# A change to a kernel

A Trainium2 kernel in raw Bass. Each change is traced through the code before it is run; then its result is given, and at the end why.

## The inputs

From the reference program:

~~~python
D_MODEL = 1024
BATCH = 1
SEQ = 512
DEPTH = 2
HEAD_DIM = 64
H_A = D_MODEL // HEAD_DIM
KV_A = 4
G_A = H_A // KV_A
WINDOW_A = 128
BLOCK_A = 128
H_B = D_MODEL // HEAD_DIM
DILATED_GROUPS = ((128, 1), (512, 4), (2048, 16))
N_GROUPS_B = len(DILATED_GROUPS)
BLOCK_B = 64
D_FF = -(-8 * D_MODEL // (3 * 256)) * 256
RMS_EPS = 1e-6
NEG = -1e30
DEPTH_2 = 1
CTX_LEN = 256
GRID_W = 64
H_M = 8
D_HM = 64
W_M = H_M * D_HM
H_R = 8
D_HR = 64
W_R = H_R * D_HR
MIX_W = W_M + W_R
W_LORA = 64
A_LORA = 64
G_LORA = 128
CONV_K = 3
CONV_CH = 2 * W_M + 3 * W_R
SECTION_WIDTHS = (W_M, W_M, W_R, W_R, W_R, W_M, W_M, 4 * H_M, W_LORA, W_LORA, A_LORA, G_LORA)
IN_COLS = sum(SECTION_WIDTHS)
SPLIT_POINTS = tuple(int(v) for v in np.cumsum(SECTION_WIDTHS)[:-1])
CHUNK = 64
N_GROUPS = 4
E_PER_GROUP = 8
N_EXPERTS = N_GROUPS * E_PER_GROUP
TOP_K_IN_GROUP = 2
D_EXPERT = 512
MOE_BLOCK = 256
ALPHA = (2.0 * DEPTH_2) ** 0.25
BETA = (8.0 * DEPTH_2) ** -0.25
DECAY_SCALE = math.exp(-0.5)
def setup_inputs(seed=0):
    out = dict(first_inputs(seed))
    for name, value in second_inputs(seed + 1).items():
        if name != "x":
            out[name + "_2"] = value
    return out
def setup_inputs(seed=0):
    import zlib
    import numpy as np
    out = dict(_drawn_inputs(seed))
    spreads = {}
    factors = {'norm_mix': 3.337,
     'sink_a': 21.344,
     'ctx_2': 3.955,
     'c_ctx_2': 3.542,
     'm_bias_i_2': 14.157,
     'm_bias_f_2': 2.698,
     'm_norm_w_2': 4.641,
     'r_kk_2': 138.409,
     'r_ka_2': 3.158,
     'r_norm_w_2': 4.119,
     'r_norm_b_2': 19.394,
     'ln2_b_2': 2.823,
     'rt_g_b_2': 19.681,
     'rt_e_b_2': 14.563}
    for name, (base, spread) in spreads.items():
        noise = np.random.default_rng([zlib.crc32(name.encode()), seed]).standard_normal(out[name].shape)
        drawn = base * np.exp(spread * noise) if base else spread * noise
        out[name] = jnp.asarray(drawn.astype(out[name].dtype))
    for name, factor in factors.items():
        out[name] = (out[name] * factor).astype(out[name].dtype)
    return out
~~~

## The kernel

This version passes the check below. Parts that the changes do not touch are left out, as marked.

~~~python
from contextlib import ExitStack
import numpy as np
import concourse.bass as bass
from concourse import mybir
F32 = mybir.dt.float32
F32R = mybir.dt.float32r
U32 = mybir.dt.uint32
FLAG = mybir.dt.bfloat16
ALU = mybir.AluOpType
ACT = mybir.ActivationFunctionType
AX = mybir.AxisListType
P = 128
# ... lines 13 to 15 left out
TT = T // P
DH = 64
# ... lines 18 to 36 left out
        self.at, self.split, self.whole_units = 0, 0, 0
# ... lines 38 to 91 left out
def over(eng, count, step, body, least=2):
# ... lines 93 to 103 left out
class Core:
    def __init__(self, nc):
        self.nc, self.retired = nc, []
    def semaphores(self, name, names):
        fresh = [self.nc.alloc_semaphore(f"{name}_{n}") for n in names]
# ... lines 109 to 112 left out
class Normed:
    NAMES = ("h_hi_ready", "h_lo_ready", "summed", "mean_ready", "root_ready", "rstd_ready", "turned", "columns_ready")
    def __init__(self, ctx, nc, c, x, h, gain, name, columns=0, fresh=False):
        self.c, self.x, self.h, self.gain, self.columns, self.fresh = c, x, h, gain, columns, fresh
        self.squares = ctx.enter_context(nc.sbuf_tensor(f"{name}_squares", [P, 2, T], F32)) if fresh else None
# ... lines 118 to 173 left out
class Squares:
    NAMES = ("squared", "added_up")
# ... lines 176 to 190 left out
def ffn_stage(nc, c, w, h, x, gain, name, next_gain=None, ahead=1, rows=()):
    with ExitStack() as ctx:
        def sb(n, shape, dt=F32):
            return ctx.enter_context(nc.sbuf_tensor(f"{name}_{n}", shape, dt))
        hidden = sb("hidden_hi", [P, FC, T], F32R), sb("hidden_lo", [P, FC, T], F32R)
        silu, whole = sb("silu", [P, 2, T]), sb("whole", [P, 2, T])
        normed, squares_of = Normed(ctx, nc, c, x, h, gain, name), sb("squares", [P, 2, T])
# ... lines 198 to 201 left out
        sq = Squares(c, x, squares_of, (squares, added_up))
# ... lines 203 to 315 left out
class ContextNorm:
    NAMES = ("ctx_summed", "ctx_mean_ready", "ctx_centered", "ctx_squared", "ctx_square_summed", "ctx_var_ready", "ctx_root_ready",
# ... lines 318 to 374 left out
def out_stage(nc, c, w, o, parts, x, name, kept=None, context=None):
    BANKS = 7 if context else 8
    with ExitStack() as ctx:
        chunk_done, added, o_hi_ready, o_ready, x_back, squared, added_up, *more = c.semaphores(
            name, ("chunk_done", "added", "o_hi_ready", "o_ready", "x_back", "squared", "added_up") + (ContextNorm.NAMES if context else ()))
        sq = Squares(c, x, ctx.enter_context(nc.sbuf_tensor(f"{name}_squares", [P, 2, T], F32)), (squared, added_up))
# ... lines 381 to 462 left out
def project_a_stage(nc, c, w, h, x, x_of, ident, gain, q, k_, v, scale, constants):
    KVC = 2
    bank = c.bank
    with ExitStack() as ctx:
        normed = Normed(ctx, nc, c, x, h, gain, "proj_a", columns=1, fresh=True)
        fresh = c.semaphores("proj_a", normed.names() + ("chunk_done", "copied", "v_done", "v_copied", "scale_loaded",
# ... lines 469 to 554 left out
class Modulation:
    NAMES = ("cleared", "spread_ready", "pick_ready", "rows_turned", "strips_added", "mod_ready", "mod1_ready")
    def __init__(self, ctx, nc, c, w, cond, bias, mod, mod1):
        def sb(n, shape):
            return ctx.enter_context(nc.sbuf_tensor(f"ada_{n}", shape, F32))
# ... lines 560 to 603 left out
def attention_stage(nc, c, w, items, name, sink, project=None, modulation=None):
# ... lines 605 to 608 left out
    SB = LAG + 1
    HALVES = range(2)
    with ExitStack() as ctx:
        def sb(n, shape):
            return ctx.enter_context(nc.sbuf_tensor(f"{name}_{n}", shape, F32))
# ... lines 614 to 886 left out
        normed = Normed(ctx, nc, c, x, h, gain, "v_b", columns=2)
# ... lines 888 to 955 left out
DM = 512
MC = DM // P
NH = 8
CTX = 256
TA = CTX + T
TAT = TA // P
# ... lines 962 to 965 left out
LN_EPS = 1e-6
# ... lines 967 to 978 left out
class Entry:
    NAMES = ("zeroed", "mean_ready", "floor_ready", "power_ready", "power_root_ready", "x_scale_ready", "centered", "squared", "square_summed",
# ... lines 981 to 983 left out
        self.z, self.sq = room[:, 0:DC, :], room[:, DC:DC + 2, :]
# ... lines 985 to 991 left out
        for to, of in self.loads:
# ... lines 993 to 1062 left out
    def step(ins, wait=True):
        ins.then_inc(sem, 1)
        count[0] += 1
        if wait:
            eng.wait_ge(sem, count[0])
        return count[0]
# ... lines 1069 to 1079 left out
        (self.dve_step, self.neg_ready, self.exp_ready, self.ln_ready, self.pre_ready, self.post_ready, self.turned, self.cleared) = semaphores
# ... lines 1081 to 1092 left out
        self.step = chain_of(dve, self.dve_step)
# ... lines 1094 to 1360 left out
def mlstm_stage(nc, c, u, g, hsum):
    with ExitStack() as ctx:
        def sb(n, shape):
            return ctx.enter_context(nc.sbuf_tensor(f"ml_{n}", shape, F32))
# ... lines 1365 to 1368 left out
        SB = 3
        sq = nc.alloc_sbuf_tensor_at("ml_key_squares", [P, SB, TA], F32, offset=c.ring_at + 4 * 26 * P)
# ... lines 1371 to 1383 left out
        with nc.Block() as block:
            @block.tensor
            def _(pe):
# ... lines 1387 to 1413 left out
                for n, (d, p, t) in enumerate(steps):
                    if n < shown[0]:
# ... lines 1416 to 1418 left out
                        pe.matmul(c.wide[2][rows, T:TA], c.same[:, 48:80], sq[:, n % SB, 0:CTX], start=True, stop=True).then_inc(square_summed, 1)
# ... lines 1420 to 1465 left out
            def _(dve):
                dve.memset(state[:, :, :, :], 0.0).then_inc(state_step, 1)
                dve.memset(hsum[:, :, :], 0.0).then_inc(state_step, 1)
# ... lines 1469 to 1492 left out
                for n, (d, p, t) in enumerate(steps):
                    following = shown[shown.index(n) + 1] if n in shown[:-1] else None
                    if p < TAT - 1:
# ... lines 1496 to 1499 left out
                        dve.tensor_tensor(kw[:, n % 2, :].rearrange("p (h e) -> p h e", e=DH),
                                          ktm[:, t, :].rearrange("p (h e) -> p h e", e=DH),
                                          wts.unsqueeze(2).broadcast_to([P, NH, DH]), ALU.mult).then_inc(kw_ready, 1)
# ... lines 1503 to 1511 left out
                    if t >= 2:
                        for q in range(2):
# ... lines 1514 to 1522 left out
                            dve.reciprocal(small[:, 2, i % 2, :], small[:, 1, i % 2, :]).then_inc(den_step, 1)
# ... lines 1524 to 1531 left out
                    if p < TAT - 1:
                        dve.wait_ge(gain_done, n + 1)
                        dve.tensor_tensor(state[:, d, :, :], state[:, d, :, :],
                                          g.decay[:, d, :, t:t + 1].broadcast_to([P, MC, DH + 1]), ALU.mult).then_inc(state_step, 1)
# ... lines 1536 to 1540 left out
def rwkv_prepare_stage(nc, c, u, r, f, rates_of, mask_loads, ident, begun):
    N = 2 * MC
    RB = 2
    with ExitStack() as ctx:
        def sb(n, shape):
            return ctx.enter_context(nc.sbuf_tensor(f"rp_{n}", shape, F32))
# ... lines 1547 to 1570 left out
        weights1, since = rates[:, 0:DM], rates[:, DM:].rearrange("p (d t) -> p d t", d=2)
# ... lines 1572 to 1578 left out
        with nc.Block() as block:
# ... lines 1580 to 1596 left out
            def _(pool):
# ... lines 1598 to 1607 left out
                pool.wait_ge(turned, TAT)
                pool.wait_ge(bonus_ready, MC)
                for y in begun:
                    pool.tensor_copy(y, ident.unsqueeze(1).broadcast_to([P, 2 * MC, DH]))
            @block.tensor
            def _(pe):
# ... lines 1614 to 1656 left out
                def turn(t):
# ... lines 1658 to 1663 left out
                    mm.then_inc(turned, 1)
# ... lines 1665 to 1699 left out
            def _(act):
# ... lines 1701 to 1720 left out
                def values(t):
                    act.wait_ge(turned, t + 1)
# ... lines 1723 to 1755 left out
            def _(dve):
# ... lines 1757 to 1776 left out
                def gain(d):
                    step(dve.tensor_tensor(f.gain[:, d, :, :], edges[:, d, 1, :, :], edges[:, d, 0, :, :], ALU.subtract))
# ... lines 1779 to 1786 left out
                dve.tensor_copy(heads.rearrange("p m (a q) -> p (m a) q", a=2), c.ident[:, 0:P:16].unsqueeze(2).broadcast_to([P, 2 * MC, DH])).then_inc(heads_ready, 1)
                dve.reciprocal(rn[:, :], rn[:, :]).then_inc(rn_ready, 1)
# ... lines 1789 to 1819 left out
def rwkv_stage(nc, c, r, f, masks, hsum, mixed, mo, room):
    with ExitStack() as ctx:
        def sb(n, shape, dt=F32):
            return ctx.enter_context(nc.sbuf_tensor(f"rw_{n}", shape, dt))
        both = range(2)
        G = [nc.alloc_sbuf_tensor_at("rw_G0", [P, 2, NH, 4 * P], F32, offset=room.ring_at), sb("G1", [P, 2, NH, 4 * P])]
        F0 = nc.alloc_sbuf_tensor_at("rw_F0", [P, 2, MC, 4, P], F32, offset=room.x_at)
        XT1, full0, F1 = sb("XT1", [P, 2, NH, DH]), sb("full0", [P, NH, P]), sb("F1", [P, MC, 4, P])
        X, XT = [f.X0, f.X1], [f.XT0, XT1]
        sb("x_and_first_factors", [P, 3 * 2 * NH * DH + MC * 4 * P])
        full = [full0, sb("full1", [P, NH, P])]
        def F(p, d):
            if p == 0:
                return f.first[d]
            return F0[:, p % 2, :, :, :] if d == 0 else (f.first[1], F1)[p % 2]
        Q = [sb(f"Q{d}", [P, NH, DH]) for d in both]
        tm = [sb(f"tm{d}", [P, 2, DM]) for d in both]
# ... lines 1837 to 1853 stand in the diff
        LAST = LEVELS - 1
        def tile(p, d):
            return ORDER[d][p]
        def place(h):
            return h % 2 * 4 + h // 2
# ... lines 1859 to 1870 left out
        with nc.Block() as block:
# ... lines 1872 to 1883 left out
            def _(pool):
                def fill(p, d):
# ... lines 1886 to 1888 left out
                    for y in (X, XT):
                        pool.tensor_copy(y[d][:, p % 2, :, :], masks.ident[:, :].unsqueeze(1).broadcast_to([P, NH, DH])).then_inc(filled[d], 1)
# ... lines 1891 to 1896 left out
                pool.tensor_copy(XT[1][:, 0, :, :], masks.ident[:, :].unsqueeze(1).broadcast_to([P, NH, DH])).then_inc(filled[1], 2)
# ... lines 1898 to 1915 left out
            def _(pe):
                def starts(p, d):
                    if p == 0:
                        pe.wait_ge(f.first_here[d], 16 * MC)
                    else:
                        pe.wait_ge(loaded[p % 2][d], 16 * ((p + 1) // 2))
# ... lines 1922 to 1928 stand in the diff
                            mm = pe.matmul(side[d][h % 2][half[1 - b], m * DH:(m + 1) * DH], F(p, d)[rows, m, 0, half[b]],
                                           F(p, d)[rows, m, 2, half[b]], start=True, stop=True)
                    mm.then_inc(au_done[d], 1)
                def pairs(p, d, m):
                    if m == 0:
                        pe.wait_ge(x_started[d], 2 * (p + 1))
                    else:
                        pe.wait_ge(pair_masked[d], p * NH + 2 * m)
# ... lines 1937 to 1951 left out
                def q_step(p, k, d, g):
                    n = step_no(p, k, g)
                    if k == 1:
                        pe.wait_ge(x_started[d], 2 * (p + 1))
                        pe.wait_ge(pair_masked[d], p * NH + 4 * g + 4)
# ... lines 1957 to 1960 left out
                    for e in range(4):
                        h = 4 * g + e
                        dst = QB[:, e * DH:(e + 1) * DH]
                        if k < LAST:
                            for b in both:
                                mm = pe.matmul(dst[half[b]], G[1 - p % 2][half[1 - b], d, h, half[b]], X[d][half[1 - b], p % 2, h, :], start=True, stop=True)
                        else:
                            a = source(d)
                            mm = pe.matmul(dst[half[1 - a]], G[1 - p % 2][half[1 - a], d, h, half[1 - a]], X[d][half[1 - a], p % 2, h, :], start=True, stop=True)
                    mm.then_inc(q_done[d], 1)
                def xx_step(p, k, d, g):
# ... lines 1972 to 1977 left out
                    if k < LAST and earlier_x(p, k, d, g) >= 1:
                        pe.wait_ge(x_taken, earlier_x(p, k, d, g))
# ... lines 1980 to 1991 left out
                def turn(p, d):
                    pe.wait_ge(pair_masked[d], min(p + 2, TAT) * NH)
# ... lines 1994 to 1997 left out
                def chain(p, d, part):
                    t = tile(p, d)
                    pairs_of_heads = [(m, [(a, half[a], slice((2 * m + a) * DH, (2 * m + a + 1) * DH)) for a in both]) for m in range(MC)]
                    if part == 0:
                        if p < TAT - 1:
                            pe.wait_ge(tm_copied[d], 2 * (p + 1))
                        else:
                            pe.wait_ge(pair_masked[d], TAT * NH)
                        pe.wait_ge(s_ready[d], p + 1)
# ... lines 2007 to 2013 left out
                    elif part == 1:
# ... lines 2015 to 2018 left out
                    elif part == 2:
# ... lines 2020 to 2024 left out
                        for h in range(NH):
                            for b in both:
                                mm = pe.matmul(side[d][h % 2][half[b], h // 2 * DH:(h // 2 + 1) * DH], full[d][:, h, half[b]], base[d][:, h, :],
                                               start=True, stop=True)
                        mm.then_inc(u_done[d], 1)
                    else:
                        pe.wait_ge(u_ready[d], 2 * p + 2)
                        if t >= 2:
# ... lines 2033 to 2035 left out
                            for m, heads in pairs_of_heads:
                                for a, rows, hs in heads:
                                    pe.matmul(side[d][0][rows, m * P:(m + 1) * P], r.vtm[:, t, hs], G[1 - p % 2][:, d, 2 * m + a, 3 * P:4 * P], start=False, stop=False)
                                for a, rows, hs in heads:
                                    mm = pe.matmul(side[d][0][rows, m * P:(m + 1) * P], U[d][:, place(2 * m + a), :], G[1 - p % 2][:, d, 2 * m + a, P:2 * P],
                                                   start=False, stop=m == MC - 1)
                            mm.then_inc(y_done[d], 1)
                        if p < TAT - 1:
                            for m, heads in pairs_of_heads:
                                ms = slice(m * DH, (m + 1) * DH)
                                for a, rows, hs in heads:
                                    pe.matmul(side[d][1][rows, ms], tm[d][:, 0, hs], U[d][:, place(2 * m + a), :], start=True, stop=False)
                                for a, rows, hs in heads:
                                    mm = pe.matmul(side[d][1][rows, ms], tm[d][:, 1, hs], r.vtm[:, t, hs], start=False, stop=True)
# ... lines 2050 to 2055 stand in the diff
                        mm.then_inc(turned, 1)
                for d in both:
                    starts(0, d)
                for m in range(MC):
                    for d in both:
                        pairs(0, d, m)
                for p in range(TAT):
                    for k in range(1, LEVELS):
                        for s in range(SLOTS):
# ... lines 2065 to 2068 left out
                            elif k >= 2:
                                xx_step(p, k - 1, 1, 1)
                            elif p >= 1:
                                xx_step(p - 1, LAST, 1, 1)
                            at = SLOTS * (k - 1) + s
                            if p >= 1:
                                if at in (0, 1):
                                    turn(p - 1, at)
                                elif at in (2, 3):
                                    chain(p - 1, at - 2, 0)
                                elif at in (4, 5):
                                    chain(p - 1, at - 4, 1)
                                elif at in (7, 8):
# ... lines 2082 to 2088 stand in the diff
                                    starts(p + 1, at - 14)
# ... lines 2090 to 2095 stand in the diff
            @block.vector
            def _(dve):
                for d in both:
                    dve.memset(S[d][:, :, :], 0.0).then_inc(s_ready[d], 1)
                def start_x(p, d):
# ... lines 2101 to 2103 left out
                    for a in both:
                        dve.copy_predicated(X[d][:, p % 2, a:NH:2, :], masks.level[:, d, 0, :].unsqueeze(1).broadcast_to([P, MC, DH]),
                                            by_four(side[d][a], 0)).then_inc(x_started[d], 1)
                def mask_pairs(p, d, m):
# ... lines 2108 to 2111 left out
                    for h in (2 * m, 2 * m + 1):
                        dve.wait_ge(pair_done[d], p * NH + h + 1)
                        if tile(p, d) >= 2:
                            dve.tensor_tensor(G[1 - p % 2][:, d, h, :], side[d][h % 2], masks.pair[:, d, :], ALU.mult).then_inc(pair_masked[d], 1)
                        else:
                            to, of, by = (x.rearrange("p (a t) -> p a t", t=P)[:, 0:4:2, :]
                                          for x in (G[1 - p % 2][:, d, h, :], side[d][h % 2], masks.pair[:, d, :]))
                            dve.tensor_tensor(to, of, by, ALU.mult).then_inc(pair_masked[d], 1)
                    if m % 2 == 1:
                        g = m // 2
                        dve.wait_ge(pair_masked[d], p * NH + 4 * g + 4)
                        if p == 0 and d == 1 and g == 0:
                            dve.wait_ge(filled[1], filled_by(0, 1))
                        for b in both:
                            dve.copy_predicated(XT[d][half[b], p % 2, group(g), :],
                                                masks.level[half[1 - b], 1 - d, 0, :].unsqueeze(1).broadcast_to([DH, 4, DH]),
                                                G[1 - p % 2][half[1 - b], d, group(g), half[b]]).then_inc(xt_started[d], 1)
                def grow(p, k, d, g):
                    dve.wait_ge(xx_done[d], step_no(p, k, g) + 1)
                    if k < LAST:
                        dve.copy_predicated(X[d][:, p % 2, group(g), :], masks.level[:, d, k, :].unsqueeze(1).broadcast_to([P, 4, DH]),
                                            by_four(XB, 0)).then_inc(x_taken, 1)
                        dve.copy_predicated(XT[d][:, p % 2, group(g), :], masks.level[:, 1 - d, k, :].unsqueeze(1).broadcast_to([P, 4, DH]),
# ... lines 2135 to 2140 left out
                def finish(p, d):
# ... lines 2142 to 2144 left out
                    if t >= 2:
                        dve.wait_ge(y_done[d], sum(q >= 2 for q in ORDER[d][:p + 1]))
                        y, part = mixed[:, MC:, (t - 2) * P:(t - 1) * P], side[d][0].rearrange("p (m t) -> p m t", t=P)
                        if ORDER[1 - d].index(t) > p:
                            dve.tensor_copy(y, part).then_inc(y_added[d], 1)
                        else:
                            dve.wait_ge(y_added[1 - d], sum(q >= 2 for q in ORDER[1 - d][:ORDER[1 - d].index(t) + 1]))
                            dve.tensor_tensor(y, y, part, ALU.add).then_inc(y_added[d], 1)
                    if p < TAT - 1:
                        dve.tensor_tensor(S2[d][:, :, :], S[d][:, :, :], by_four(side[d][1], 0), ALU.add).then_inc(s2_ready[d], 1)
                        dve.wait_ge(s2_ready[d], p + 1)
                        dve.tensor_tensor(S[d][:, :, :], S2[d][:, :, :], f.gain[:, d, :, t:t + 1].broadcast_to([P, MC, DH]),
                                          ALU.mult).then_inc(s_ready[d], 1)
# ... lines 2158 to 2175 stand in the diff
                    dve.scalar_tensor_tensor(out=mixed[:, m, :], in0=side[m // 2][m % 2], scalar=c.cols[:, COLS["m_norm_w"] + m:COLS["m_norm_w"] + m + 1],
                                             in1=mo[:, m, :], op0=ALU.mult, op1=ALU.mult).then_inc(mixed_ready, 1)
                for d in both:
                    start_x(0, d)
                for m in range(MC):
                    for d in both:
                        mask_pairs(0, d, m)
                for p in range(TAT):
                    for k in range(1, LEVELS):
                        for s in range(SLOTS):
                            if s >= 1:
                                grow(p, k, (s - 1) % 2, (s - 1) // 2)
                            elif k >= 2:
                                grow(p, k - 1, 1, 1)
                            elif p >= 1:
                                grow(p - 1, LAST, 1, 1)
# ... lines 2192 to 2206 stand in the diff
                                if at >= 16:
                                    mask_pairs(p + 1, at % 2, (at - 16) // 2)
                grow(TAT - 1, LAST, 1, 1)
                for d in both:
                    finish(TAT - 1, d)
            @block.scalar
            def _(act):
# ... lines 2214 to 2224 left out
                def carry(p, d, part):
                    if part == 0:
                        act.wait_ge(baseT_done[d], p + 1)
                        act.copy(baseT[d], side[d][0].rearrange("p (m t) -> p m t", t=P)).then_inc(baseT_ready[d], 1)
                    elif part == 1:
                        act.wait_ge(base_done[d], p + 1)
                        act.copy(base[d][:, :, :], side[d][1].rearrange("p (h e) -> p h e", e=DH)).then_inc(base_ready[d], 1)
                    else:
                        act.wait_ge(u_done[d], p + 1)
                        for a in both:
                            act.copy(U[d][:, group(a), :], by_four(side[d][a], 0)).then_inc(u_ready[d], 1)
                for p in range(TAT):
                    for k in range(1, LEVELS):
                        for s in range(SLOTS):
                            carry_q(p, k, s % 2, s // 2)
                            at = SLOTS * (k - 1) + s
                            if p >= 1:
                                if at in (0, 1):
                                    carry_turned(p - 1, at)
                                elif at in (2, 3):
                                    carry(p - 1, at - 2, 0)
# ... lines 2246 to 2256 stand in the diff
class HeadNorm:
    NAMES = ("hn_heads_ready", "hn_summed", "hn_centered", "hn_squared", "hn_square_summed", "hn_var_ready", "hn_root_ready", "hn_rstd_ready",
             "hn_gain_ready", "hn_spread", "hn_shift_ready", "hn_scaled", "hn_gained", "hn_mixed_ready", "x_back")
    def __init__(self, ctx, nc, c, mixed, g, bonus):
        self.c, self.g, self.bonus = c, g, bonus
        self.y = [mixed[:, MC + m, :] for m in range(MC)]
        self.sq, self.gain = (ctx.enter_context(nc.sbuf_tensor(f"hn_{n}", [P, MC, T], F32)) for n in ("sq", "gain"))
        self.rstd = ctx.enter_context(nc.sbuf_tensor("hn_rstd", [P, T], F32))
        self.heads = ctx.enter_context(nc.sbuf_tensor("hn_heads", [P, MC, P], F32))
    def use(self, semaphores):
        n = len(self.NAMES)
        (self.heads_ready, self.summed, self.centered, self.squared, self.square_summed, self.var_ready, self.root_ready, self.rstd_ready,
         self.gain_ready, self.spread, self.shift_ready, self.scaled, self.gained, self.mixed_ready, self.x_back) = semaphores[:n]
# ... lines 2270 to 2277 left out
    def tensor_squares(self, pe):
        for m in range(MC):
            pe.wait_ge(self.squared, m + 1)
            pe.matmul(self.c.bank[5][32 * m:32 * m + 32, :], self.c.same[:, 48:80], self.sq[:, m, :], start=True, stop=True).then_inc(self.square_summed, 1)
# ... lines 2282 to 2287 left out
    def vector(self, dve):
# ... lines 2289 to 2292 left out
        dve.tensor_copy(self.heads.rearrange("p m (a q) -> p (m a) q", a=2),
                        c.ident[:, 0:P:16].unsqueeze(2).broadcast_to([P, 2 * MC, DH])).then_inc(self.heads_ready, 1)
        dve.wait_ge(self.square_summed, MC)
        dve.tensor_scalar(self.rstd[:, :], c.bank[5], 1.0 / DH, GN_EPS, ALU.mult, ALU.add).then_inc(self.var_ready, 1)
        for m in range(MC - 2):
            self.shift(dve, m)
        dve.wait_ge(self.root_ready, 1)
        dve.reciprocal(self.rstd[:, :], self.rstd[:, :]).then_inc(self.rstd_ready, 1)
# ... lines 2301 to 2303 left out
        for m in range(MC):
# ... lines 2305 to 2311 left out
            dve.tensor_tensor(self.y[m], self.y[m], self.bonus[:, m, :], ALU.add).then_inc(self.mixed_ready, 1)
# ... lines 2313 to 2315 left out
    def scalar(self, act):
        for m in range(MC):
            act.wait_ge(self.centered, m + 1)
            act.activation(self.sq[:, m, :], self.y[m], ACT.Square).then_inc(self.squared, 1)
        act.wait_ge(self.var_ready, 1)
        act.activation(self.rstd[:, :], self.rstd[:, :], ACT.Sqrt).then_inc(self.root_ready, 1)
        for m in range(MC):
            act.activation(self.gain[:, m, :], self.g[:, m, :], ACT.Copy, scale=self.col("r_norm_w", m)).then_inc(self.gain_ready, 1)
class RowNorm:
    NAMES = ("norm_step", "measured", "root_ready")
    def __init__(self, sb, steps):
        self.parts, self.stats, self.rstd, self.eps = sb("norm_parts", [P, 2, 6]), sb("norm_stats", [P, steps, 2]), sb("norm_rstd", [P, steps]), sb("norm_eps", [P, 1])
    def use(self, semaphores):
        self.norm_step, self.measured, self.root_ready = semaphores[:3]
        return semaphores[3:]
    def begin(self, dve):
        self.step = chain_of(dve, self.norm_step)
        self.step(dve.memset(self.eps[:, :], LN_EPS))
    def vector(self, dve, n, src, mid, dst, scale, shift):
# ... lines 2335 to 2338 left out
        dve.scalar_tensor_tensor(out=mid, in0=src, scalar=self.stats[:, n, 0:1], in1=scale, op0=ALU.subtract, op1=ALU.mult)
        dve.wait_ge(self.root_ready, n + 1)
        self.step(dve.reciprocal(self.rstd[:, n:n + 1], self.rstd[:, n:n + 1]))
        return dve.scalar_tensor_tensor(out=dst, in0=mid, scalar=self.rstd[:, n:n + 1], in1=shift, op0=ALU.mult, op1=ALU.add)
    def scalar(self, act, n):
        act.wait_ge(self.measured, n + 1)
        act.activation(self.rstd[:, n:n + 1], self.stats[:, n, 1:2], ACT.Sqrt, bias=self.eps[:, 0:1]).then_inc(self.root_ready, 1)
NOBODY = 1 << 20
def route_stage(nc, c, w, o, x, kept, g, bonus, rows, hT, consts, loads, route, tokens, tail_loads, tail_loaded, tail_rows, pair_rows, out, places):
    NR = E_GROUPS + EXPERTS
    rt, rt_bias, iota, earlier, pairs = consts
    with ExitStack() as ctx:
        def sb(n, shape, dt=F32):
            return ctx.enter_context(nc.sbuf_tensor(f"rt_{n}", shape, dt))
        L, flags = sb("L", [P, TT, EXPERTS]), sb("flags", [P, 2, P], FLAG)
        normed, h = route.normed, route.tokens
# ... lines 2355 to 2366 left out
        fresh = c.semaphores("route", list(RowNorm.NAMES) + list(HeadNorm.NAMES) + [
# ... lines 2368 to 2370 left out
        (tile_done, x_turned, x_grown, gated, added, normed_ready, tokens_ready, h_turned, h_copied, loaded, logits_done,
         dve_step, shifted, exp_ready, gap_ready, odds_ready, members_ready, ranks_done, tokens_stored, low_ready, named_ready,
         slots_done, marked, blank_ready) = head.use(norm.use(fresh))
# ... lines 2374 to 2379 left out
        before, total = counts[:, 0:TT * EXPERTS], counts[:, TT * EXPERTS:]
        logits, SLOTS_AT = c.bank[2][:, 0:TT * NR], c.bank[1][:, 0:2 * P]
        TURN = c.wide[0], c.wide[2]
        with nc.Block() as block:
# ... lines 2384 to 2404 left out
            def _(pe):
                def tile(t, halves, first_k, last_k):
                    for k in range(first_k, last_k):
                        if k >= MC:
                            pe.wait_ge(head.mixed_ready, k - MC + 1)
# ... lines 2410 to 2416 left out
                def turn_x(t, half):
                    n = 2 * t + half
                    if n == 0:
                        pe.wait_ge(head.x_back, 16)
                        pe.wait_ge(head.var_ready, 1)
# ... lines 2422 to 2492 left out
            def _(dve):
# ... lines 2494 to 2522 left out
                step(dve.tensor_tensor(lg8[:, :, 0:E_GROUPS], by_tile[:, :, 0:E_GROUPS],
                                       rt_bias[:, 0:E_GROUPS].unsqueeze(1).broadcast_to([P, TT, E_GROUPS]), ALU.add), False)
# ... lines 2525 to 2530 left out
                dve.tensor_tensor(eg[:, :, :], lg8[:, :, 0:E_GROUPS], top[:, :, 0:1].broadcast_to([P, TT, E_GROUPS]), ALU.subtract).then_inc(shifted, 1)
# ... lines 2532 to 2541 left out
                dve.tensor_tensor(sums[:, :, 2], top[:, :, 1], top[:, :, 0], ALU.subtract).then_inc(gap_ready, 1)
# ... lines 2543 to 2623 left out
class Tail:
    def __init__(self, sb, route, both, rows, rows_loaded, pair_rows, out, squares, semaphores):
        self.route, self.x, self.both, self.rows, self.rows_loaded, self.pair_rows, self.out = route, route.normed, both, rows, rows_loaded, pair_rows, out
# ... lines 2627 to 2643 left out
    def scalar(self, act):
# ... lines 2645 to 2647 left out
        def square(t):
# ... lines 2649 to 2652 left out
            act.activation(self.rstd[:, t:t + 1], self.rstd[:, t:t + 1], ACT.Sqrt, bias=self.eps[:, 0:1], scale=1.0 / D).then_inc(self.root_ready, 1)
# ... lines 2654 to 2661 left out
    def vector(self, dve):
# ... lines 2663 to 2681 left out
        def finish(t):
# ... lines 2683 to 2685 left out
            dve.wait_ge(self.root_ready, t + 1)
# ... lines 2687 to 2699 left out
def experts_of(nc, c, w, route, tokens, pair_rows, tail_rows, rows_loaded, out, sb, places, tokens_stored, logits_done, blank_ready, semaphores):
    ALL = U_EXPERT * EXPERTS
    base = w.at + U_OUT2
    def at(n, place, shape, dt=F32):
        return nc.alloc_sbuf_tensor_at(f"ex_{n}", shape, dt, offset=places[place])
    w_hi, w_lo = [[at(f"{n}{i}", f"{n}{i}", [P, UNIT], F32R) for i in range(RING)] for n in ("w_hi", "w_lo")]
    both = [at(f"both{t}", place, [P, 2, D])[:, :, :] for t, place in enumerate(("w_hi2", "w_hi3", "w_lo2", "w_lo3"))]
# ... lines 2707 to 2716 left out
    GATE, UP, DOWN, XT, HT = c.bank[0], c.bank[1], c.bank[2:4], c.wide[2], c.bank[6]
# ... lines 2718 to 2778 left out
            def step(e, j2, s):
                if 1 <= s <= EXPERTS - AHEAD:
                    pool.wait_ge(x_turned, e + s)
                    take_rows(e, j2, s + AHEAD - 1, 2 * e + 2 * s + AHEAD - 2)
                if s >= 1:
                    g = s - 1
                    pool.wait_ge(low_read, e + (g + 2))
                    pool.wait_ge(high_read, e + (g + 2))
                    indices(give[g % 2][:, :], route.slots[:, 1, bass.ds(TT * j2 + r + TT * g, 1)],
                            2 * e + min(2 * s + AHEAD - 1, EXPERTS + s - 1))
                    pool.indirect_dma_start(pair_rows, bass.IndirectOffsetOnAxis(give[g % 2][:, 0:1], 0), results[:, g % 2, :], None,
                                            bounds_check=last_pair, oob_is_err=False).then_inc(scattered[g % 2], 16)
# ... lines 2791 to 2801 left out
        def step(e, j2, s):
            if s < EXPERTS:
                pe.wait_ge(x_ready, e + (s + 1))
                for n in range(4):
                    at = gate_up_at(s, n)
                    pe.wait_ge(w.used, U_EXPERT * e + (base + at + 1))
                    for i in range(4):
                        k = n % 2 * 4 + i
                        mm = products((GATE, UP)[n // 2][:, :], x_hi[s % 2][:, k * P:(k + 1) * P], x_lo[s % 2][:, k * P:(k + 1) * P],
                                      w_hi[at % RING][:, i * T:(i + 1) * T], w_lo[at % RING][:, i * T:(i + 1) * T], k == 0, k == DC - 1)
                    mm.then_inc(unit_used, 1)
            if s < EXPERTS - 1:
                turn_rows(e, j2, s + 1)
            if s >= 1:
                pe.wait_ge(h_ready, e + s)
                pe.wait_ge(low_read, e + s)
                pe.wait_ge(high_read, e + s)
                for n in range(2):
                    at = down_at(s - 1, n)
                    pe.wait_ge(w.used, U_EXPERT * e + (base + at + 1))
                    for i in range(2):
                        k = n * 2 + i
                        for half in range(2):
                            b = i * D + half * T
                            mm = products(DOWN[half][:, :], h_hi[:, k * P:(k + 1) * P], h_lo[:, k * P:(k + 1) * P],
                                          w_hi[at % RING][:, b:b + T], w_lo[at % RING][:, b:b + T], k == 0, k == EC - 1)
                    mm.then_inc(unit_used, 1)
            if s < EXPERTS:
                pe.wait_ge(hidden_ready, e + (s + 1))
                for q in range(EC):
                    mm = pe.transpose(HT[:, q * P:(q + 1) * P], hidden[:, q * P:(q + 1) * P], c.ident[:, :])
                mm.then_inc(h_turned, 1)
# ... lines 2834 to 2842 left out
        def step(e, j2, s):
            if 1 <= s < EXPERTS:
                for n in range(2):
                    hi(act, e, down_at(s - 1, n))
            if s < EXPERTS:
                act.wait_ge(unit_used, U_EXPERT * e + (gate_up_at(s, 1) + 1))
                act.activation(silu[:, :], GATE[:, :], ACT.Silu).then_inc(silu_ready, 1)
            if s < EXPERTS - 1:
                hi(act, e, gate_up_at(s + 1, 0))
                x_part(e, s + 1)
                hi(act, e, gate_up_at(s + 1, 1))
                hi(act, e, gate_up_at(s + 1, 2))
            elif s == EXPERTS - 1:
                for n in range(2):
                    hi(act, e, down_at(s, n))
            if s >= 1:
                g = s - 1
                act.wait_ge(unit_used, U_EXPERT * e + (down_at(g, 1) + 1))
                act.wait_ge(scattered[g % 2], 8 * e + 16 * (g // 2 + 1))
                act.copy(results[:, g % 2, 0:T], DOWN[0][:, :]).then_inc(low_read, 1)
            if s < EXPERTS - 1:
                hi(act, e, gate_up_at(s + 1, 3))
            if s < EXPERTS:
                act.wait_ge(h_turned, e + (s + 1))
                act.copy(h_hi[:, :], HT[:, :]).then_inc(h_hi_ready, 1)
# ... lines 2868 to 2882 left out
        def step(e, j2, s):
            if 1 <= s < EXPERTS:
                for n in range(2):
                    lo(dve, e, down_at(s - 1, n))
            if s < EXPERTS:
                dve.wait_ge(silu_ready, e + (s + 1))
                dve.wait_ge(unit_used, U_EXPERT * e + (gate_up_at(s, 3) + 1))
                dve.tensor_tensor(hidden[:, :], silu[:, :], UP[:, :], ALU.mult).then_inc(hidden_ready, 1)
            if s < EXPERTS - 1:
                lo(dve, e, gate_up_at(s + 1, 0))
                x_part(e, s + 1)
                lo(dve, e, gate_up_at(s + 1, 1))
                lo(dve, e, gate_up_at(s + 1, 2))
            elif s == EXPERTS - 1:
                for n in range(2):
                    lo(dve, e, down_at(s, n))
            if s >= 1:
                g = s - 1
                dve.wait_ge(unit_used, U_EXPERT * e + (down_at(g, 1) + 1))
                dve.wait_ge(scattered[g % 2], 8 * e + 16 * (g // 2 + 1))
                dve.tensor_tensor(results[:, g % 2, T:D], DOWN[1][:, :], tail_rows[0][:, T:D], ALU.mult).then_inc(high_read, 1)
            if s < EXPERTS - 1:
                lo(dve, e, gate_up_at(s + 1, 3))
            if s < EXPERTS:
                dve.wait_ge(h_hi_ready, e + (s + 1))
                dve.tensor_tensor(h_lo[:, :], HT[:, :], h_hi[:, :].bitcast(F32), ALU.subtract).then_inc(h_ready, 1)
# ... lines 2909 to 2930 left out
def second_block(nc, c, w, a, x, mod, mod1, mod_rows, ctx_parts, out, upto, dump):
    with ExitStack() as block_ctx:
        def sb(n, shape, dt=F32):
            return block_ctx.enter_context(nc.sbuf_tensor(n, shape, dt))
# ... lines 2935 to 2938 left out
        route.normed = nc.alloc_sbuf_tensor_at("y2", [P, TT, D], F32, offset=kept_at)
# ... lines 2940 to 2942 left out
        def at(part, which=0, plus=False):
            return lambda k: (mod1 if plus else mod)[:, part * DC + k, which:which + 1]
        with ExitStack() as mixer_ctx:
            def sm(n, shape, dt=F32):
                return mixer_ctx.enter_context(nc.sbuf_tensor(n, shape, dt))
# ... lines 2948 to 2955 left out
            hsum, mixed = view(0, TT, DM), view(0, DC, T)
# ... lines 2957 to 2962 left out
            with ExitStack() as in_ctx:
                def si(n, shape, dt=F32):
                    return in_ctx.enter_context(nc.sbuf_tensor(n, shape, dt))
# ... lines 2966 to 2971 left out
                with ExitStack() as m_ctx:
                    def smm(n, shape, dt=F32):
                        return m_ctx.enter_context(nc.sbuf_tensor(n, shape, dt))
# ... lines 2975 to 2979 left out
                    with ExitStack() as p_ctx:
                        def sp_(n, shape, dt=F32):
                            return p_ctx.enter_context(nc.sbuf_tensor(n, shape, dt))
# ... lines 2983 to 3048 left out
    at = 0
# ... lines 3050 to 3057 left out
def first_block(nc, c, w, a, x, mod, mod1, mod_rows, ctx_parts, upto, dump):
    with ExitStack() as first:
        h = tuple(first.enter_context(nc.sbuf_tensor(n, [P, DC, T], F32R)) for n in ("h_hi", "h_lo"))
        w.hi = [first.enter_context(nc.sbuf_tensor(f"unit_hi{i}", [P, UNIT], F32R)) for i in range(2)]
        c.rstd, c.squares = (first.enter_context(nc.sbuf_tensor(n, [P, T], F32)) for n in ("rstd", "squares"))
        c.rstd_columns = first.enter_context(nc.sbuf_tensor("rstd_columns", [P, 4, TT], F32))
        with ExitStack() as layer:
            def sl(n, shape):
                return layer.enter_context(nc.sbuf_tensor(n, shape, F32))
# ... lines 3067 to 3086 left out
        with ExitStack() as layer:
            def sl(n, shape, dt=F32):
                return layer.enter_context(nc.sbuf_tensor(n, shape, dt))
# ... lines 3090 to 3103 left out
def program(nc, a, out, upto=99, dump=None):
    with ExitStack() as ctx:
        def sb(n, shape, dt=F32):
            return ctx.enter_context(nc.sbuf_tensor(n, shape, dt))
# ... lines 3108 to 3122 left out
        w = Weights(ring, a["weights"], [nc.alloc_semaphore(f"loaded{i}") for i in range(RING)],
                    nc.alloc_semaphore("used"), nc.alloc_semaphore("unit_hi_ready"), nc.alloc_semaphore("unit_lo_ready"), units)
# ... lines 3125 to 3178 left out
    at = np.cumsum([0, DM, DM, DM, DM, DM, DM, DM, 4 * NH, 64, 64, 64, P])
# ... lines 3180 to 3216 left out
    before = [i[:, None] < i[None, :], i[:, None] > i[None, :]]
# ... lines 3218 to 3285 left out
~~~

## The check

Each version is built for the chip and then run in the instruction-level simulator with its race detector on. The run must end, and the outputs must be finite and agree with the reference within bounds. A version can fail by a data race, a semaphore race, a deadlock, NaN or inf, wrong values, a read of memory that it has not written, or a refusal by the build. The simulator fills memory that was never written with NaN and refuses most reads of bytes that still belong to an earlier tile.

## Change 1, to the kernel above

~~~diff
--- before.py
+++ after.py
@@ -1837,17 +1837,17 @@
         base, U = [sb(f"base{d}", [P, NH, DH]) for d in both], [sb(f"U{d}", [P, NH, DH]) for d in both]
         baseT = [base[d][:, :, :].rearrange("p h e -> p (h e)").rearrange("p (m t) -> p m t", t=P) for d in both]
         S, S2 = [sb(f"S{d}", [P, MC, DH]) for d in both], [sb(f"S2{d}", [P, MC, DH]) for d in both]
-        sq, st = base[0][:, :, :].rearrange("p h e -> p (h e)"), sb("st", [P, TT, 4, NH])
+        sq, st = U[0][:, :, :].rearrange("p h e -> p (h e)"), sb("st", [P, TT, 4, NH])
         names = ("loaded0", "loaded1", "au_done", "filled", "x_started", "pair_done", "pair_masked", "xt_started", "q_done", "q_ready",
                  "xx_done", "x_ready", "diagonal_ready", "cleared", "tm_done", "tm_copied", "base_done", "base_ready", "u_done",
                  "u_ready", "y_done", "y_added", "gain_done", "s2_ready", "s_ready", "baseT_done", "baseT_ready")
         fresh = c.semaphores("rw", [f"{n}{d}" for n in names for d in both] + ["norm_step", "var_ready", "root_ready", "normed", "turned", "mixed",
-                                                                               "x_taken"])
+                                                                               "x_taken", "root_inverted"])
         loaded = fresh[0:2], fresh[2:4]
         (au_done, filled, x_started, pair_done, pair_masked, xt_started, q_done, q_ready, xx_done, x_ready, diagonal_ready, cleared,
          tm_done, tm_copied, base_done, base_ready, u_done, u_ready, y_done, y_added, gain_done, s2_ready,
          s_ready, baseT_done, baseT_ready) = [fresh[n:n + 2] for n in range(4, 2 * len(names), 2)]
-        norm_step, var_ready, root_ready, normed, turned, mixed_ready, x_taken = fresh[2 * len(names):]
+        norm_step, var_ready, root_ready, normed, turned, mixed_ready, x_taken, root_inverted = fresh[2 * len(names):]
         QB, XB, XTB = c.bank[0], c.bank[1], c.bank[2:4]
         side = [c.bank[4:6], c.bank[6:8]]
         half = [slice(0, DH), slice(DH, P)]
@@ -1922,7 +1922,7 @@
                     if p >= 2:
                         pe.wait_ge(s_ready[d], p)
                     elif p == 1:
-                        pe.wait_ge(mixed_ready, MC)
+                        pe.wait_ge(pair_masked[d], NH)
                     for h in range(NH):
                         rows, m = half[h % 2], h // 2
                         for b in both:
@@ -2050,6 +2050,8 @@
                             mm.then_inc(gain_done[d], 1)
                 def turn_hidden():
                     pe.wait_ge(normed, TT)
+                    for d in both:
+                        pe.wait_ge(s_ready[d], TAT)
                     for m in range(MC):
                         for t in range(TT):
                             mm = pe.transpose(side[m // 2][m % 2][:, t * P:(t + 1) * P], hsum[:, t, m * P:(m + 1) * P], c.ident[:, :])
@@ -2082,7 +2084,7 @@
                                     chain(p - 1, at - 7, 2)
                                 elif at in (10, 11):
                                     chain(p - 1, at - 10, 3)
-                            elif at == 12:
+                            if p == TAT - 1 and at == 14:
                                 turn_hidden()
                             if p + 1 < TAT:
                                 if at in (14, 15):
@@ -2090,6 +2092,7 @@
                                 elif at >= 16:
                                     pairs(p + 1, at % 2, (at - 16) // 2)
                 xx_step(TAT - 1, LAST, 1, 1)
+                pe.wait_ge(mixed_ready, MC)
                 for part in range(4):
                     for d in both:
                         chain(TAT - 1, d, part)
@@ -2158,18 +2161,26 @@
                 step = chain_of(dve, norm_step)
                 def by_head(x):
                     return x.rearrange("p (h e) -> p h e", e=DH)
-                def center_hidden(t):
+                def center_hidden(t, part):
                     x = by_head(hsum[:, t, :])
-                    step(dve.tensor_reduce(st[:, t, 0, :], x, AX.X, ALU.add))
-                    step(dve.tensor_scalar(st[:, t, 0, :], st[:, t, 0, :], 1.0 / DH, None, ALU.mult))
-                    step(dve.tensor_tensor(x, x, st[:, t, 0, :].unsqueeze(2).broadcast_to([P, NH, DH]), ALU.subtract))
-                    step(dve.tensor_tensor(sq, hsum[:, t, :], hsum[:, t, :], ALU.mult))
-                    step(dve.tensor_reduce(st[:, t, 1, :], by_head(sq), AX.X, ALU.add))
-                    dve.tensor_scalar(st[:, t, 1, :], st[:, t, 1, :], 1.0 / DH, LN_EPS, ALU.mult, ALU.add).then_inc(var_ready, 1)
+                    if part == 0:
+                        step(dve.tensor_reduce(st[:, t, 0, :], x, AX.X, ALU.add))
+                        step(dve.tensor_scalar(st[:, t, 0, :], st[:, t, 0, :], 1.0 / DH, None, ALU.mult), False)
+                    elif part == 1:
+                        dve.wait_ge(norm_step, 5 * t + 2)
+                        step(dve.tensor_tensor(x, x, st[:, t, 0, :].unsqueeze(2).broadcast_to([P, NH, DH]), ALU.subtract), False)
+                    elif part == 2:
+                        dve.wait_ge(norm_step, 5 * t + 3)
+                        step(dve.tensor_tensor(sq, hsum[:, t, :], hsum[:, t, :], ALU.mult), False)
+                    else:
+                        dve.wait_ge(norm_step, 5 * t + 4)
+                        step(dve.tensor_reduce(st[:, t, 1, :], by_head(sq), AX.X, ALU.add))
+                        dve.tensor_scalar(st[:, t, 1, :], st[:, t, 1, :], 1.0 / DH, LN_EPS, ALU.mult, ALU.add).then_inc(var_ready, 1)
                 def scale_hidden(t):
                     x = by_head(hsum[:, t, :])
                     dve.wait_ge(root_ready, t + 1)
-                    step(dve.reciprocal(st[:, t, 3, :], st[:, t, 2, :]))
+                    dve.reciprocal(st[:, t, 3, :], st[:, t, 2, :]).then_inc(root_inverted, 1)
+                    dve.wait_ge(root_inverted, t + 1)
                     dve.tensor_tensor(x, x, st[:, t, 3, :].unsqueeze(2).broadcast_to([P, NH, DH]), ALU.mult).then_inc(normed, 1)
                 def mix_hidden(m):
                     dve.wait_ge(turned, MC)
@@ -2192,15 +2203,14 @@
                             at = SLOTS * (k - 1) + s
                             if p >= 1 and at in (12, 13):
                                 finish(p - 1, at - 12)
-                            if p == 0:
-                                if at in (2, 4, 6, 8):
-                                    center_hidden(at // 2 - 1)
-                                elif at in (9, 10):
-                                    for t in range(2 * (at - 9), 2 * (at - 9) + 2):
-                                        scale_hidden(t)
-                                elif at in (13, 14):
-                                    for m in range(2 * (at - 13), 2 * (at - 13) + 2):
-                                        mix_hidden(m)
+                            if 1 <= p <= TT:
+                                if 1 <= at <= 4:
+                                    center_hidden(p - 1, at - 1)
+                                elif at == 11:
+                                    scale_hidden(p - 1)
+                            if p == TAT - 1 and at in (16, 17):
+                                for m in range(2 * (at - 16), 2 * (at - 16) + 2):
+                                    mix_hidden(m)
                             if p + 1 < TAT:
                                 if at in (15, 16):
                                     start_x(p + 1, at - 15)
@@ -2246,11 +2256,11 @@
                                 elif at in (4, 5):
                                     carry(p - 1, at - 4, 1)
                                 elif at in (7, 8):
+                                    if at == 7 and p <= TT:
+                                        act.wait_ge(var_ready, p)
                                     carry(p - 1, at - 7, 2)
-                            elif at in (3, 5, 7, 9):
-                                t = at // 2 - 1
-                                act.wait_ge(var_ready, t + 1)
-                                act.activation(st[:, t, 2, :], st[:, t, 1, :], ACT.Sqrt).then_inc(root_ready, 1)
+                                elif at == 10 and p <= TT:
+                                    act.activation(st[:, p - 1, 2, :], st[:, p - 1, 1, :], ACT.Sqrt).then_inc(root_ready, 1)
                 for part in range(3):
                     for d in both:
                         carry(TAT - 1, d, part)
~~~

### Trace

1. The hunks in order.
 - Names: `sq` moves from `base[0]` to `U[0]`, and the semaphore `root_inverted` is added last in both the name list and the unpacking.
 - `starts`: at p == 1 the wait becomes `pair_masked[d] >= NH` in place of `mixed_ready >= MC`.
 - `turn_hidden`: gains waits on `s_ready[d] >= TAT`; it writes all four `side` banks.
 - PE loop: `turn_hidden` moves from p = 0, at = 12 to p = TAT-1, at = 14.
 - PE tail: a wait on `mixed_ready` is added before the last chains.
 - DVE helpers: `center_hidden` is cut into four parts, and `scale_hidden` uses `root_inverted`.
 - DVE loop: centring and scaling move to p = 1..4, mixing to p = 5, at = 16 and 17.
 - ACT loop: waits on `var_ready` at at = 7, and runs the Sqrt at at = 10.

2. Sizes. T = 512, so TT = 4; TA = 768, so TAT = 6; MC = 4, NH = 8, DH = 64. `pairs(p + 1, at % 2, (at - 16) // 2)` needs m = 0..3, so `at` runs 0..23 with SLOTS = 4 and k = 1..6. `U[0]` is [128, 8, 64], which flattens to [128, 512], the width of `hsum[:, t, :]`. The operands stay SBUF fp32 on DVE, so nothing new is illegal.

3. The norm_step counts. Part 0 increments twice (5t+1 waited, 5t+2 not). Part 1 waits 5t+2 and makes 5t+3. Part 2 waits 5t+3 and makes 5t+4. Part 3 waits 5t+4, makes 5t+5 and waits for it. At t = 0 this is 2, 3, 4, 5; at t = 3 it is 17, 18, 19, 20. The reciprocal must no longer count, and it does not: it increments `root_inverted`, waited at t+1. Each same-engine read-after-write has its wait, which the Trainium skill's VectorE page requires, since DRAIN alone does not make such a read safe. Only DVE increments these two, so no wait is ambiguous.

4. Can `sq` overwrite a `U[0]` that PE still reads? At iteration p, slot 3, DVE writes `sq`. The previous user is `chain(p-2, 0, 3)`, issued by PE in iteration p-1, slot 10; its y and gain matmuls read `U[0]`. DVE ran `finish(p-2, 0)` at slot 12 of that iteration, and its S2 add reads `side[0][1]`, the gain output. The wait before that add stands in left-out lines. The printed increment `mm.then_inc(gain_done[d], 1)` follows the gain group, and the state add would be wrong without a wait on it. For p = 1 there is no previous user at all. The ACT write of `U[0]` is ordered before PE through `u_ready`, hence before DVE as well.

5. Can ACT overwrite `sq` too early? At p = 1, slot 7, ACT waits `var_ready >= 1` before `carry(0, 0, 2)`. That increment belongs to the `tensor_scalar` that follows `step(dve.tensor_reduce(st[:, t, 1, :], by_head(sq), ...))`, whose completion DVE has waited for. For p = 4 the value is 4. At p = 5 no centring takes place, so no wait is needed. The line `act.wait_ge(var_ready, p)` closes it.

6. Sqrt and scaling. ACT at slot 10 reads `st[:, p-1, 1, :]` after the slot 7 wait of the same iteration. DVE at slot 11 waits `root_ready >= p`. Could this be a cycle? DVE reaches part 3 at slot 4 after `grow(p, 1, 1, 1)`, which needs PE and ACT only through slot 4, so ACT's slot 7 wait is met. ACT's slot 10 needs `carry_q(p, 3, 0, 1)`, whose input comes from PE at slot 10, and DVE's own `grow(p, 3, 0, 1)` at slot 11 depends on that already. ACT's carry at slots 7 and 8 depends on `u_done`, from PE at the same slots. There is no cycle.

7. `starts(1, d)`, in iteration 0 at slots 14 and 15, overwrites `side[d]`. The earlier contents are the p = 0 pair products. `mask_pairs(0, d, m)` increments `pair_masked[d]` once per head on reading them, 8 in total, and `start_x(0, d)` reads earlier still. The removed `mixed_ready` wait guarded hidden transposes that are no longer there at p = 0. The remaining readers of `xt_started` use G in SBUF. Value 8 is therefore exactly the last PSUM read.

8. `turn_hidden` at p = 5, slot 14. `normed` reaches 4 at p = 4. `s_ready[d]` is 1 from the memset plus 5 from `finish(0..4, d)`, which is 6 = TAT. The last comes from DVE at slots 12 and 13 of p = 5, which needs PE only through slot 13 (gain at 10 and 11, grow at 13). PE stopped at 14 has already issued its slot 14 products, so it is released.

9. Are the four side banks free then? The y read sits ahead of the S2 add in DVE's in-order queue, and S waits on `s2_ready` before `s_ready` is incremented. ACT's reads of u were finished when PE passed `u_ready >= 2p + 2` in part 3, and its base reads came earlier. The p = 5 pairs were masked before `turn(4, d)` passed `min(p + 2, TAT) * NH` = 48. No `starts` or `pairs` runs at p = 5. During mixing, PE uses banks 0 to 3 only, so there is no bank conflict of the kind the skill's PSUM page warns of.

10. Mixing. `hsum` and `mixed` are both `view(0, ...)`; 4·512 elements for hsum cover mixed rows 0..3, and y goes to `mixed[:, MC:]`, so early y writes miss hsum. `mix_hidden` waits `turned >= MC`, four increments each after its four transposes, before overwriting hsum's bytes. `mo` is now read later; its allocation is left out, and no printed write of this stage touches it.

11. The tail. PE passes `mixed_ready >= 4` after `xx_step(5, LAST, 1, 1)`; DVE mixed at slots 16 and 17, before its remaining grows, and for the mixing needs nothing from PE after the tail wait. `chain(5, ...)` then writes side banks that have been read. The new wait is present.

12. Semaphore supply. One more of 256 is used, and the total in use cannot be formed from the printed lines. Unpacking eight trailing names matches eight strings.

13. Weighing. No certain fault appears. The riskiest access is the shared `U[0]`: its write side is held by `finish` and its reuse side by `act.wait_ge(var_ready, p)`. Next come the side banks, held by `s_ready >= TAT` and `mixed_ready >= MC`. The unseen points are the place of `mo` and the gain wait in `finish`. The forecast is that the version passes.

Verdict before the run: it passes the check (chance of passing: 88 in 100).

### Result

The version passed the check. It also gave the right result on a Trainium2 chip.

## Why change 1 passed

A near version read memory that it had not written, or went out of bounds:

~~~text
RuntimeError: Attempt to read data for sbuf tensor pair_mask_13632 (id: 122) accessed memory that's potentially conflicting with
  - rw_sq (line 1823, 
~~~

From that version to this one:

~~~diff
--- before.py
+++ after.py
@@ -1838,5 +1838,5 @@
         baseT = [base[d][:, :, :].rearrange("p h e -> p (h e)").rearrange("p (m t) -> p m t", t=P) for d in both]
         S, S2 = [sb(f"S{d}", [P, MC, DH]) for d in both], [sb(f"S2{d}", [P, MC, DH]) for d in both]
-        sq, st = sb("sq", [P, DM])[:, :], sb("st", [P, TT, 4, NH])
+        sq, st = U[0][:, :, :].rearrange("p h e -> p (h e)"), sb("st", [P, TT, 4, NH])
         names = ("loaded0", "loaded1", "au_done", "filled", "x_started", "pair_done", "pair_masked", "xt_started", "q_done", "q_ready",
                  "xx_done", "x_ready", "diagonal_ready", "cleared", "tm_done", "tm_copied", "base_done", "base_ready", "u_done",
@@ -2205,6 +2205,6 @@
                                 finish(p - 1, at - 12)
                             if 1 <= p <= TT:
-                                if at in (2, 3, 7, 8):
-                                    center_hidden(p - 1, (2, 3, 7, 8).index(at))
+                                if 1 <= at <= 4:
+                                    center_hidden(p - 1, at - 1)
                                 elif at == 11:
                                     scale_hidden(p - 1)
@@ -2257,7 +2257,8 @@
                                     carry(p - 1, at - 4, 1)
                                 elif at in (7, 8):
+                                    if at == 7 and p <= TT:
+                                        act.wait_ge(var_ready, p)
                                     carry(p - 1, at - 7, 2)
                                 elif at == 10 and p <= TT:
-                                    act.wait_ge(var_ready, p)
                                     act.activation(st[:, p - 1, 2, :], st[:, p - 1, 1, :], ACT.Sqrt).then_inc(root_ready, 1)
                 for part in range(3):
~~~

The easiest place to break is the scratch `sq` for the squares, which now has to live while the chains run.

In the near version it was `sb("sq", [P, DM])[:, :]`, a new tensor of 512 fp32, 2048 bytes per partition. The message says that a read of `pair_mask_13632` met memory potentially conflicting with `rw_sq`. The new tensor therefore lay on bytes still held by the pair mask, likely read through `masks.pair[:, d, :]` in `mask_pairs`. The mask's placement is not printed. The rule comes from the message and the stated check: the simulator refuses most reads of bytes that still belong to an earlier tile.

This version allocates nothing for the squares: `sq` is a view of `U[0]`. That holds only inside a window. The squares are written at slot 3 and reduced at slot 4. ACT writes `U[0]` at slot 7, after `act.wait_ge(var_ready, p)`, and `var_ready` is incremented behind the waited reduction. With the near version's slots (2, 3, 7, 8), squares and sum would have stood at 7 and 8, in the path of `carry(p - 1, 0, 2)`; sharing `U[0]` at those slots was not run.

On the other side, PE's reads of `U[0]` end in `chain(p - 2, 0, 3)`, one iteration earlier. The S2 add in `finish` uses that chain's gain product, but the wait on it is left out.

The trace in hindsight. The forecast was right. Steps 4 and 5 decided it: they bound the use of `U[0]` from both sides, with slot 3, slot 7 and the `var_ready` values 1 and 4 counted correctly; slot 4 stands in step 6. Step 4 rested on a left-out wait on `gain_done`, steps 6 and 8 on left-out bodies of PE and ACT, and step 10 left the place of `mo` open; the simulator pass and the right chip result show no fault at these points in those runs, without showing the lines. Step 12 could not form the semaphore total; the build accepted it. The trace did not say why a tensor of its own would fail: the near run adds that.

To carry over. When a kernel moves scratch work to a phase where its old buffer is busy, check whether a new tensor's bytes overlap a live one; if another buffer is borrowed instead, check its last earlier read and its next write by name and slot.
